# A change to a kernel

A Trainium2 kernel in Tile for eight cores. Each change is traced through the code before it is run; then its result is given, and at the end why.

## The inputs

From the reference program:

~~~python
D_MODEL = 1024
BATCH = 1
SEQ = 256
DEPTH = 2
N_META = 16
BLOCK = 128
WINDOW = 128
HEAD_DIM = 64
N_Q_HEADS = D_MODEL // HEAD_DIM
N_KV_HEADS = 4
Q_PER_KV = N_Q_HEADS // N_KV_HEADS
QKV_DIM = (N_Q_HEADS + 2 * N_KV_HEADS) * HEAD_DIM
RWKV_HEAD = 64
RWKV_HEADS = D_MODEL // RWKV_HEAD
DECAY_LORA = max(32, int(round(1.8 * D_MODEL ** 0.5 / 32)) * 32)
AAA_LORA = max(32, int(round(1.8 * D_MODEL ** 0.5 / 32)) * 32)
GATE_LORA = max(32, int(round(0.6 * D_MODEL ** 0.8 / 32)) * 32)
N_MIX = 6
D_FF = 7 * D_MODEL // 2
N_EXPERTS = 8
TOP_K = 2
N_ATTN = (DEPTH + 1) // 2
N_RWKV = DEPTH // 2
NORM_EPS = 1e-5
GN_EPS = 64e-5
kernel_name = 'hybrid_swa_sink_rwkv7_moe_meta'
~~~

The reference program's inputs, by name, type and shape, before any split over the cores:

~~~text
x: bfloat16 [1, 256, 1024]
meta_tokens: bfloat16 [16, 1024]
mixer_norm: bfloat16 [2, 1024]
ffn_norm: bfloat16 [2, 1024]
attn_w_qkv: bfloat16 [1, 1024, 1536]
attn_q_norm: bfloat16 [1, 64]
attn_k_norm: bfloat16 [1, 64]
attn_sinks: bfloat16 [1, 16]
attn_w_o: bfloat16 [1, 1024, 1024]
rwkv_mix: bfloat16 [1, 6, 1024]
rwkv_w0: bfloat16 [1, 1024]
rwkv_w1: bfloat16 [1, 1024, 64]
rwkv_w2: bfloat16 [1, 64, 1024]
rwkv_a0: bfloat16 [1, 1024]
rwkv_a1: bfloat16 [1, 1024, 64]
rwkv_a2: bfloat16 [1, 64, 1024]
rwkv_g1: bfloat16 [1, 1024, 160]
rwkv_g2: bfloat16 [1, 160, 1024]
rwkv_k_k: bfloat16 [1, 1024]
rwkv_k_a: bfloat16 [1, 1024]
rwkv_r_k: bfloat16 [1, 16, 64]
rwkv_w_r: bfloat16 [1, 1024, 1024]
rwkv_w_k: bfloat16 [1, 1024, 1024]
rwkv_w_v: bfloat16 [1, 1024, 1024]
rwkv_w_o: bfloat16 [1, 1024, 1024]
rwkv_gn_w: bfloat16 [1, 1024]
rwkv_gn_b: bfloat16 [1, 1024]
ffn_w_gate: bfloat16 [1, 1024, 3584]
ffn_w_up: bfloat16 [1, 1024, 3584]
ffn_w_down: bfloat16 [1, 3584, 1024]
moe_router: bfloat16 [1, 1024, 8]
moe_w_gate: bfloat16 [1, 8, 1024, 3584]
moe_w_up: bfloat16 [1, 8, 1024, 3584]
moe_w_down: bfloat16 [1, 8, 3584, 1024]
~~~

## The kernel

This version passes the check below. Parts that the changes do not touch are left out, as marked.

~~~python
import numpy as np
import concourse.bass as bass
import concourse.tile as tile
from concourse import mybir
BF = mybir.dt.bfloat16
F32 = mybir.dt.float32
F32R = mybir.dt.float32r
ALU = mybir.AluOpType
ACT = mybir.ActivationFunctionType
AX = mybir.AxisListType
S8 = ("core_a", "core_b", "hbm")
RG = [list(range(8))]
T = 272
NT = 256
EPS = 1e-5
GN_EPS = 64e-5
WN = (33, 30, 30, 30, 30, 24, 22, 20, 8)
# ... lines 18 to 23 stand in the diff
        "attn_w_o": (None, None, S8),
        "rwkv_w0": (None, S8),
        "rwkv_w2": (None, None, S8),
        "rwkv_a0": (None, S8),
        "rwkv_a2": (None, None, S8),
        "rwkv_g2": (None, None, S8),
        "rwkv_k_k": (None, S8),
        "rwkv_k_a": (None, S8),
        "rwkv_r_k": (None, S8, None),
        "rwkv_w_r": (None, None, S8),
        "rwkv_w_k": (None, None, S8),
        "rwkv_w_v": (None, None, S8),
        "rwkv_w_o": (None, None, S8),
# ... lines 37 to 45 left out
def _consts():
    ident = np.eye(128, dtype=np.float32)
# ... lines 48 to 50 left out
    for q0 in (0, 16, 144):
        qq = q + q0
        ok = (k <= qq) & ((k < 16) | ((qq - k) < 128))
        am.append(np.where(ok, 0.0, -1e30))
# ... lines 55 to 63 left out
    for s in (1, 2, 4, 8, 16, 32):
        lv.append(((l // (2 * s) == c // (2 * s)) & (l % (2 * s) >= s) & (c % (2 * s) < s)).astype(np.float32))
# ... lines 66 to 69 left out
    iota = np.broadcast_to(np.arange(1, C_ + 1, dtype=np.float32), (128, C_))
    return (ident, attn_mask, np.concatenate([blk, tri, hs, iota], 1), np.eye(8, dtype=np.float32), triu)
def kernel(tc, ins, outs):
    nc = tc.nc
    out = outs[0]
    pid = nc.partition_id()
# ... lines 76 to 83 left out
    cf_d = nc.inline_tensor(cf_np, name="cf_t")
# ... lines 85 to 87 left out
    with es:
        mw = es.enter_context(tc.sbuf_pool(name="mw", bufs=7))
        P = es.enter_context(tc.sbuf_pool(name="pers", bufs=1))
        PS = es.enter_context(tc.psum_pool(name="ps", bufs=8))
        PR = es.enter_context(tc.sbuf_pool(name="rw", bufs=1))
        LNEXP = "natural_log_exp_and_others"
        def after(later, earlier, sync=False):
            tc.add_manual_dep(later.ins, earlier.ins.name,
                              mybir.DependencyInfo(mybir.DependencyClass.Sync if sync else mybir.DependencyClass.NoSync, mybir.DependencyReason.DATA),
                              reason="order")
        def preload(after_inst=None):
            if after_inst is None:
                nc.scalar.preload_act_table_set(LNEXP)
            else:
                with tc.issue_after(after_inst.ins):
                    nc.scalar.preload_act_table_set(LNEXP)
        def ps(name, dt=F32):
            return PS.tile([128, 512 if dt == F32 else 1024], dt, tag="ps", name=name)
        def allgather(dst, src, pat):
            with tc.collective(replica_groups=RG, shared_outs=[dst], sems=1) as cc:
                (r,) = cc.sems
                inc = cc.remote_dma_broadcast_einops(dst, src, remote_sem=r, repeat=pat)
                cc.wait_inc(r, inc, acquire=[dst])
            return last_bcast()
# ... lines 112 to 120 left out
        SW = A.enter_context(tc.sbuf_pool(name="saw", bufs=1))
        A1 = ExitStack()
        SA = A1.enter_context(tc.sbuf_pool(name="sa", bufs=1))
# ... lines 124 to 129 left out
        W = ins["attn_w_qkv"][0]
        wqb = SA.tile([128, 8, 256], BF, name="wqb")
        KV0 = (pid // 2) * 64
        ident_s = P.tile([128, 128], BF, name="ident_s")
        cst = P.tile([128, NC_], BF, name="cst")
        nc.sync.dma_start(out=xt[:, 1, :], in_=ins["x"][0, 0:128, :])
        nc.scalar.dma_start(out=vrA[:, :], in_=flat(ins["mixer_norm"][0:1, :]))
        nc.sync.dma_start(out=xt[:, 2, :], in_=ins["x"][0, 128:256, :])
        nc.scalar.dma_start(out=ident_s[:], in_=id_d[:, :])
        nc.scalar.dma_start(out=xt[0:16, 0, :], in_=ins["meta_tokens"][:, :])
        nc.sync.dma_start(out=wqb[:, :, 0:128], in_=W[:, bass.ds(pid * 128, 128)].rearrange("(k p) c -> p k c", p=128))
        nc.sync.dma_start(out=wqb[:, :, 128:192], in_=W[:, bass.ds(KV0 + 1024, 64)].rearrange("(k p) c -> p k c", p=128))
        nc.sync.dma_start(out=wqb[:, :, 192:256], in_=W[:, bass.ds(KV0 + 1280, 64)].rearrange("(k p) c -> p k c", p=128))
        for i_, nm in enumerate(("attn_q_norm", "attn_k_norm")):
            nc.sync.dma_start(out=vrB[i_:i_ + 1, :].rearrange("a (b c) -> a b c", b=2), in_=ins[nm][0:1, :].unsqueeze(1).to_broadcast([1, 2, 64]))
        nc.sync.dma_start(out=cst[:], in_=cst_d[:, :])
        sink_b = SA.tile([128, 2], BF, name="sink_b")
        nc.sync.dma_start(out=sink_b[:], in_=ins["attn_sinks"][0].partition_broadcast(128))
# ... lines 148 to 153 left out
        wo = SW.tile([128, 8, 128], BF, name="wo")
        nc.sync.dma_start(out=wo[:], in_=ins["attn_w_o"][0].rearrange("(k p) c -> p k c", p=128))
# ... lines 156 to 161 left out
        vload(flat(ins["ffn_norm"][:, :]))
        wg = SW.tile([128, 8, 448], BF, name="wg")
        nc.sync.dma_start(out=wg[:], in_=ins["ffn_w_gate"][0].rearrange("(k p) c -> p k c", p=128))
        wu = SW.tile([128, 8, 448], BF, name="wu")
        nc.sync.dma_start(out=wu[:], in_=ins["ffn_w_up"][0].rearrange("(k p) c -> p k c", p=128))
        vload(flat(ins["mixer_norm"][1:2, :]))
        vload(flat(ins["rwkv_mix"][0]))
        vload(ins["rwkv_w0"][:, :])
        vload(ins["rwkv_a0"][:, :])
        vload(ins["rwkv_k_k"][:, :])
        vload(ins["rwkv_k_a"][:, :])
        vload(flat(ins["rwkv_r_k"][0]))
        vload(ins["rwkv_gn_w"][:, :])
        vload(ins["rwkv_gn_b"][:, :])
        NR = row
        wd = SW.tile([112, 4, 1024], BF, name="wd")
        nc.sync.dma_start(out=wd[:], in_=ins["ffn_w_down"][0].rearrange("(k p) c -> p k c", p=112))
# ... lines 179 to 184 stand in the diff
        wr = PR.tile([128, 8, RW], BF, name="wr")
# ... lines 186 to 207 stand in the diff
        NY = 2
        moe = {}
        def moe_tiles(g, mw):
            tg = mw.tile([128, 8, 256], BF, tag="mg", name=f"mg{g}")
            tu = mw.tile([128, 8, 256], BF, tag="mu", name=f"mu{g}")
            td = mw.tile([128, 2, 1024], BF, tag="md", name=f"md{g}")
            moe[g] = (tg, tu, td)
        for g in range(7):
            moe_tiles(g, mw)
        def moe_piece(g, w):
            t = moe[g][w]
            if w < 2:
                src = ins[("moe_w_gate", "moe_w_up")[w]][0, 0, :, g * 256:(g + 1) * 256]
            else:
                src = ins["moe_w_down"][0, 0, g * 256:(g + 1) * 256, :]
            return nc.sync.dma_start(out=t[:], in_=src.rearrange("(k p) c -> p k c", p=128))
        ident = ident_s[:]
# ... lines 225 to 230 left out
        iota = cst[:, o_ + 642:o_ + 642 + C_]
        ident_t = P.tile([128, 128], F32, name="ident_t")
        nc.gpsimd.tensor_copy(out=ident_t[:], in_=ident)
        ident_f = ident_t[:]
        ones = P.tile([128, 128], BF, name="ones")
        nc.vector.memset(ones[:], 1.0)
        oneF = P.tile([128, 128], F32, name="oneF")
        nc.gpsimd.memset(oneF[:], 1.0)
        epsc = P.tile([128, 5], F32, name="epsc")
        for i_, v_ in enumerate((1024.0 * EPS, 64.0 * EPS, GN_EPS, 0.0, 5.545177444479562)):
            nc.gpsimd.memset(epsc[:, i_:i_ + 1], v_)
        def rstd(dst, src, e, np_=128):
            nc.scalar.activation(out=dst, in_=src, func=ACT.Ln, bias=epsc[0:np_, e:e + 1])
            return nc.scalar.activation(out=dst, in_=dst, func=ACT.Exp, scale=-0.5)
        def warm(rhs, n):
            wp = ps("warm")
            for _ in range(n):
                nc.tensor.matmul(wp[:, 0:rhs.shape[-1]], ones[:], rhs, start=True, stop=True)
        warm(ones[:], WN[0])
        cpA = ps("cpA", BF)
        nc.tensor.transpose(cpA[:, 0:8], vrA[:, :], ident[0:8, 0:8])
# ... lines 252 to 257 left out
        def ssq_sq(h8, n, name, pool):
            sq = pool.tile([128, 8, n], BF, name=name + "_sq")
            anc = nc.vector.tensor_tensor(out=sq[:, 0:4, :], in0=h8[:, 0:4, :], in1=h8[:, 0:4, :], op=ALU.mult)
            nc.scalar.activation(out=sq[:, 4:8, :], in_=h8[:, 4:8, :], func=ACT.Square)
            return sq, anc
        def ssq_r(sq, n, name, pool):
            sp = ps(name + "_sp")
            for kt in range(8):
                nc.tensor.matmul(sp[:, 0:n], ones[:], sq[:, kt, :], start=(kt == 0), stop=(kt == 7))
# ... lines 267 to 271 left out
        for kt in range(8):
            tp = ps("xtp", BF)
            for b in (1, 2, 0):
                o, n = BL[b]
                nc.tensor.transpose(tp[:, o:o + n], xt[0:n, b, kt * 128:(kt + 1) * 128], ident[0:n, 0:n])
            if kt % 2:
                nc.scalar.activation(out=xT[:, kt, :], in_=tp[:, 0:T], func=ACT.Copy, scale=colA[:, kt:kt + 1])
            else:
                nc.vector.tensor_scalar(out=xT[:, kt, :], in0=tp[:, 0:T], scalar1=colA[:, kt:kt + 1], scalar2=None, op0=ALU.mult)
# ... lines 281 to 283 left out
        for b in (1, 2, 0):
            n = BL[b][1]
            nc.scalar.activation(out=junk[0:n, :], in_=xt[0:n, b, :], func=ACT.Square, accum_out=ss[0:n, b:b + 1])
# ... lines 287 to 289 left out
        nc.vector.tensor_scalar(out=e3[:], in0=ss[:], scalar1=64.0 * EPS, scalar2=65536.0 * EPS * EPS, op0=ALU.mult, op1=ALU.add)
# ... lines 291 to 294 left out
        def proj(i):
            qp = ps("qp")
            M_ = 128 if i < 2 else 64
            for kt in range(8):
                nc.tensor.matmul(qp[0:M_, 0:T], wq[:, kt, 128 * i:128 * i + M_], xT[:, kt, :], start=(kt == 0), stop=(kt == 7))
            qps.append(qp)
# ... lines 301 to 303 left out
        for i in range(2):
            q2 = SA.tile([128, T], BF, name=f"q2{i}")
            nc.scalar.activation(out=q2[:], in_=qps[i][:, 0:T], func=ACT.Square)
            q2s.append(q2)
        for i in range(2):
            np_ = ps("np")
            for b, (o, n) in enumerate(BL):
                nc.tensor.matmul(np_[:, o:o + n], e3[0:n, b:b + 1].to_broadcast([n, 128]), ident[0:n, 0:n], start=(b == 0), stop=False, skip_group_check=True)
            nps.append(np_)
# ... lines 313 to 315 left out
        nc.tensor.transpose(cpB[:, 0:2], vrB[:, :], ident[0:2, 0:2])
        nc.vector.tensor_scalar(out=gqk[:, 0:1], in0=cpB[:, 0:1], scalar1=1.0, scalar2=None, op0=ALU.mult)
        nc.vector.tensor_scalar(out=gqk[:, 1:2], in0=cpB[:, 1:2], scalar1=8.0, scalar2=None, op0=ALU.mult)
        for i in range(2):
            rq = SA.tile([128, T], F32, name=f"rq{i}")
            nc.scalar.activation(out=rq[:], in_=nps[i][:, 0:T], func=ACT.Ln)
            nc.scalar.activation(out=rq[:], in_=rq[:], func=ACT.Exp, scale=-0.5)
            q_ = SA.tile([128, T], F32R, name=f"qn{i}")
            nc.vector.scalar_tensor_tensor(out=q_[:], in0=qps[i][:, 0:T], scalar=gqk[:, i:i + 1], in1=rq[:], op0=ALU.mult, op1=ALU.mult)
            qn.append(q_)
# ... lines 326 to 329 left out
        for b, (o, n) in enumerate(BL):
            nc.tensor.transpose(vtp[0:n, 64 * b:64 * b + 64], vf[:, o:o + n], ident[0:64, 0:64])
# ... lines 332 to 336 left out
        for h in range(2):
# ... lines 338 to 342 left out
            for b in (2, 1, 0):
# ... lines 344 to 347 left out
                nc.vector.tensor_tensor_reduce(out=d["s", b][0:n, :], in0=sp[0:n, 0:KN[b]], in1=amask[0:n, b, 0:KN[b]], scale=1.0, scalar=sink[0:n, h:h + 1],
                                               op0=ALU.add, op1=ALU.max, accum_out=d["mc"][0:n, b:b + 1])
            d["nm"] = SA.tile([128, 3], F32, name=f"nm{h}")
            nc.vector.tensor_scalar(out=d["nm"][:], in0=d["mc"][:], scalar1=-1.0, scalar2=None, op0=ALU.mult)
        for h in range(2):
            d = hs_[h]
            for b in (2, 1, 0):
                n = BL[b][1]
                d["pe", b] = SA.tile([128, KN[b]], F32, name=f"pe{b}{h}")
                nc.scalar.activation(out=d["pe", b][0:n, :], in_=d["s", b][0:n, :], func=ACT.Exp, bias=d["nm"][0:n, b:b + 1], accum_out=d["lc"][0:n, b:b + 1])
            sk = SA.tile([128, 3], F32, name=f"sk{h}")
            nc.scalar.activation(out=sk[:], in_=d["nm"][:], func=ACT.Exp, bias=sink[:, h:h + 1])
            d["li"] = SA.tile([128, 3], F32, name=f"li{h}")
            nc.vector.tensor_tensor(out=d["li"][:], in0=d["lc"][:], in1=sk[:], op=ALU.add)
            nc.vector.reciprocal(out=d["li"][:], in_=d["li"][:])
        oTp = ps("oTp")
        for h in range(2):
            d = hs_[h]
            for b in (2, 1, 0):
# ... lines 367 to 369 left out
                tp = ps("ptp", BF)
                nb = b + 1
                for kb in range(nb):
                    ko, kn = BL[kb]
                    nc.tensor.transpose(tp[0:kn, kb * 128:kb * 128 + n], pb[0:n, ko:ko + kn], ident[0:n, 0:n])
                pt = SA.tile([128, 3, 128], BF, name=f"pt{b}{h}")
                d["pt", b] = pt
                nc.scalar.copy(out=pt[0:16, 0, 0:n], in_=tp[0:16, 0:n])
                if b:
                    nc.vector.tensor_copy(out=pt[:, 1:nb, 0:n], in_=tp[:, 128:128 * nb].rearrange("p (b q) -> p b q", q=128)[:, :, 0:n])
# ... lines 380 to 388 left out
        nc.tensor.transpose(cp[:, 0:NR], vr[0:NR, :], ident[0:NR, 0:NR])
        cols = P.tile([128, 88], F32, name="cols")
        nc.vector.tensor_copy(out=cols[:, 0:NR], in_=cp[:, 0:NR])
        g32 = P.tile([128, 24], F32, name="g32")
        nc.vector.tensor_scalar(out=g32[:], in0=cols[:, 0:24], scalar1=32.0, scalar2=None, op0=ALU.mult)
        G_F, G_M, G_R = (g32[:, 8 * i:8 * i + 8] for i in range(3))
        GMo = P.tile([128, 1], F32, name="GMo")
        nc.vector.tensor_copy(out=GMo[:], in_=g32[:, bass.ds(pid + 8, 1)])
        cb = P.tile([128, 6, 8], F32, name="cb")
        ca = P.tile([128, 6, 8], F32, name="ca")
        gr_b = G_R.unsqueeze(1).to_broadcast([128, 6, 8])
        nc.gpsimd.tensor_tensor(out=cb[:], in0=cols[:, 24:72].rearrange("p (m k) -> p m k", m=6), in1=gr_b, op=ALU.mult)
        nc.gpsimd.tensor_tensor(out=ca[:], in0=gr_b, in1=cb[:], op=ALU.subtract)
        der = P.tile([128, 4], F32, name="der")
# ... lines 403 to 411 stand in the diff
        hp_ = ps("hp_", BF)
        for b, (o, n) in enumerate(BL):
            nc.tensor.transpose(hp_[:, o:o + n], xo[0:n, b, :], ident[0:n, 0:n])
        h0 = SW.tile([128, T], F32, name="h0")
        nc.vector.tensor_copy(out=h0[:], in_=hp_[:, 0:T])
        A1.close()
        SA = A.enter_context(tc.sbuf_pool(name="sf", bufs=1, reuse_waits="tile"))
        oall = SA.tile([128, 8, T], BF, name="oall")
        allgather(oall[:], oT[:], "R p f -> S p R f")
        wra = PR.tile([128, 8, RW], BF, name="wra")
        wrb = wr
        units = []
        for o, n, mi in segs:
            for o2 in range(o, o + n, 64):
                for dst, cf_ in ((wra, ca), (wrb, cb)):
                    units.append((o2, min(64, o + n - o2), mi, dst, cf_))
        def scale(eng, u):
            o2, n2, mi, dst, cf_ = u
            return eng.tensor_tensor(out=dst[:, :, o2:o2 + n2], in0=wr[:, :, o2:o2 + n2], in1=bc(cf_[:, mi, :], 8, n2), op=ALU.mult)
# ... lines 431 to 437 stand in the diff
        h1i = nc.vector.tensor_tensor(out=h1[:], in0=ap_[:, 0:T], in1=h0[:], op=ALU.add)
        hall1 = SA.tile([128, 8, T], BF, name="hall1")
        ag2 = allgather(hall1[:], h1b[:], "R p f -> S p R f")
        pieces = [None] * 42
        def prefetch(lo, hi, anchor):
            for i_ in range(lo, hi):
                g_, w_ = divmod(i_, 3)
                d_ = moe_piece(g_, w_)
# ... lines 446 to 455 stand in the diff
            up = ps("up")
            for kt in range(8):
                nc.tensor.matmul(gp[0:112, 0:T], wg[:, kt, 112 * f:112 * f + 112], hall1[:, kt, :], start=(kt == 0), stop=(kt == 7))
            if f == 0:
                rF = ssq_r(sqF, T, "xf", SA)
            for kt in range(8):
                nc.tensor.matmul(up[0:112, 0:T], wu[:, kt, 112 * f:112 * f + 112], hall1[:, kt, :], start=(kt == 0), stop=(kt == 7))
            gs = SA.tile([112, T], F32, tag="gs", bufs=2, name="gs")
            nc.vector.tensor_tensor(out=gs[:], in0=gp[0:112, 0:T], in1=rF[0:112, :], op=ALU.mult)
# ... lines 465 to 475 stand in the diff
            for f in range(4):
                nc.tensor.matmul(dp[:, 0:T], wd[:, f, 128 * j:128 * j + 128], actT[:, f, :], start=(f == 0), stop=(f == 3))
            if j % 2:
                nc.scalar.copy(out=yb[:, j, :], in_=dp[:, 0:T])
            else:
# ... lines 481 to 490 stand in the diff
            nc.tensor.matmul(h2p[:, 0:T], ident, ya[:, r, :], start=(r == 0), stop=(r == 7))
        h2b = P.tile([128, T], BF, name="h2b")
        nc.vector.tensor_tensor(out=h2b[:], in0=h2p[:, 0:T], in1=h1[:], op=ALU.add)
        h2 = P.tile([128, T], F32, name="h2")
        nc.vector.tensor_tensor(out=h2[:], in0=h2p[:, 0:T], in1=h1[:], op=ALU.add)
        hall2 = P.tile([128, 8, T], BF, name="hall2")
        allgather(hall2[:], h2b[:], "R p f -> S p R f")
        A.close()
        mw2 = es.enter_context(tc.sbuf_pool(name="mw2", bufs=NX, reuse_waits="tile"))
        for g in range(7, 7 + NX):
# ... lines 501 to 509 stand in the diff
            return ap[:, 64 * c:64 * c + 64]
        def v5(ap):
            return ap.rearrange("p (c t) -> p c t", t=64)
        def b5(m, n=5):
            return m.unsqueeze(1).to_broadcast([128, n, 64])
        res = {}
        pp = {}
        def proj_mm(key, o, n, which, lo=0, hi=8):
            if lo == 0:
                pp[key, which] = ps("p%d" % which)
            p_ = pp[key, which]
            w_ = (wra, wrb)[which]
            for kt in range(lo, hi):
                nc.tensor.matmul(p_[0:n, 0:T], w_[:, kt, o:o + n], hall2[:, kt, :], start=(kt == 0), stop=(kt == 7))
        def proj_ev(key, n, eng):
# ... lines 525 to 528 left out
            eng.tensor_tensor(out=rs_[:, 1:T], in0=rs_[:, 1:T], in1=t2[0:n, 0:T - 1], op=ALU.add)
# ... lines 530 to 536 left out
        nc.scalar.activation(out=kq[:], in_=kr[:], func=ACT.Square, scale=cols[:, 74:75])
# ... lines 538 to 547 left out
        nc.scalar.activation(out=kinv[:], in_=kinv[:], func=ACT.Ln, scale=65536.0)
        kexp = nc.scalar.activation(out=kinv[:], in_=kinv[:], func=ACT.Exp, scale=-0.5, bias=epsc[:, 4:5])
# ... lines 550 to 553 left out
        after(nc.scalar.activation(out=lw[0:64, :], in_=res["lora"][0:64, :], func=ACT.Tanh), kexp)
        pw = ps("pw")
        nc.tensor.matmul(pw[:, 0:T], l2[0:64, :], lw[0:64, :], start=True, stop=True)
        pa = ps("pa")
        nc.tensor.matmul(pa[:, 0:T], l2[64:128, :], lw[64:128, :], start=True, stop=True)
# ... lines 559 to 565 left out
        nc.scalar.activation(out=thw[:], in_=pw[:, 0:T], func=ACT.Tanh, scale=0.5, bias=der[:, 0:1])
        tha = SB.tile([128, T], F32, name="tha")
        after(nc.scalar.activation(out=tha[:], in_=pa[:, 0:T], func=ACT.Tanh, scale=0.5, bias=der[:, 1:2]), kexp)
        lgw = SB.tile([128, TP], F32, name="lgw")
        nc.gpsimd.memset(lgw[:, 0:48], 0.0)
        nc.vector.tensor_scalar(out=lgw[:, 48:TP], in0=thw[:], scalar1=-0.5 * ED, scalar2=-0.5 * ED, op0=ALU.mult, op1=ALU.add)
# ... lines 572 to 575 left out
        nc.vector.tensor_tensor_scan(out=L[:], data0=smask[:].rearrange("p c t -> p (c t)"), data1=lgw[:], initial=0.0, op0=ALU.mult, op1=ALU.add)
        Em = SB.tile([128, TP], F32, name="Em")
        nc.scalar.activation(out=Em[:], in_=L[:], func=ACT.Exp, scale=-1.0)
# ... lines 579 to 581 left out
        at = SB.tile([128, TP], BF, name="at")
# ... lines 583 to 586 left out
        for t_ in (at, bt, ktl, vT):
            nc.gpsimd.memset(t_[:, 0:48], 0.0)
# ... lines 589 to 592 left out
        nc.vector.scalar_tensor_tensor(out=bv[:], in0=tha[:], scalar=1.0, in1=kp[:, 48:TP], op0=ALU.add, op1=ALU.mult)
# ... lines 594 to 608 left out
        nc.vector.tensor_tensor(out=v5(X0[:]), in0=v5(X0[:]), in1=b5(I64), op=ALU.add)
        XT0 = SB.tile([128, TP], BF, name="XT0")
        nc.vector.tensor_tensor(out=v5(XT0[:]), in0=v5(M[:]), in1=b5(LT1), op=ALU.mult)
        nc.vector.tensor_tensor(out=v5(XT0[:]), in0=v5(XT0[:]), in1=b5(I64), op=ALU.add)
        tok = {}
        def tokens(nm, src):
            tp = ps("tkp", BF)
            for h in H:
                for c in ALL:
                    nc.tensor.transpose(tp[h, 64 * c:64 * c + 64], src[h, 64 * c:64 * c + 64], ident[h, h])
            tt = SB.tile([128, TP], BF, name="tok_" + nm)
            nc.scalar.copy(out=tt[:], in_=tp[:, 0:TP])
            tok[nm] = tt
# ... lines 622 to 625 left out
        Af = SB.tile([128, NT], F32, name="Af")
        Bf = SB.tile([128, NT], F32, name="Bf")
        bon = SB.tile([128, NT], BF, name="bon")
        sg = SB.tile([128, T], BF, name="sg")
        sgb = SB.tile([32, T], BF, name="sgb")
        def fill0():
            kf = SB.tile([128, T], F32, name="kf")
            nc.vector.tensor_scalar(out=kf[:], in0=tha[:], scalar1=der[:, 2:3], scalar2=der[:, 3:4], op0=ALU.mult, op1=ALU.add)
# ... lines 634 to 649 left out
        def fill0c():
            proj_mm("g1b", 384, 32, 1, 4, 8)
            proj_ev("g1b", 32, nc.gpsimd)
            for dst, k_ in ((sg, "g1"), (sgb, "g1b")):
                n = dst.shape[0]
                th2 = SB.tile([n, T], F32, name="th2" + k_)
                tl_ = nc.scalar.activation(out=th2[:], in_=res[k_][:], func=ACT.Tanh, scale=0.5)
                after(tl_, kexp)
                nc.gpsimd.tensor_scalar(out=dst[:], in0=th2[:], scalar1=0.5, scalar2=0.5, op0=ALU.mult, op1=ALU.add)
        def fill2():
            nc.vector.scalar_tensor_tensor(out=bon[:], in0=res["r"][:, 16:T], scalar=cols[:, 76:77], in1=k2[:, 16:T], op0=ALU.mult, op1=ALU.mult)
            pr0 = pairs(Mak, tok["v"], ALL, "pR0")
            nc.scalar.copy(out=RA[:, :, 0:64], in_=v5(pr0[:, 0:TP]))
# ... lines 663 to 667 left out
        def fill4():
            pgf = ps("pgf")
            nc.tensor.matmul(pgf[:, 0:NT], g2a[:], sg[:, 16:T], start=True, stop=False)
            nc.tensor.matmul(pgf[:, 0:NT], g2b[:], sgb[:, 16:T], start=False, stop=True)
            pbn = ps("pbn")
            nc.tensor.matmul(pbn[:, 0:NT], blk, bon[:], start=True, stop=True)
            nc.vector.tensor_tensor(out=Bf[:], in0=res["v"][:, 16:T], in1=pbn[:, 0:NT], op=ALU.mult)
            nc.vector.scalar_tensor_tensor(out=Bf[:], in0=Bf[:], scalar=cols[:, 78:79], in1=pgf[:, 0:NT], op0=ALU.add, op1=ALU.mult)
            nc.scalar.activation(out=Af[:], in_=pgf[:, 0:NT], func=ACT.Copy, scale=cols[:, 77:78])
        k2 = fill0()
        HALF = [(0, 3), (3, 5)]
        lastx = [None]
        X = [X0[:, 64 * a:64 * b] for a, b in HALF]
        XT = [XT0[:, 64 * a:64 * b] for a, b in HALF]
        Mh = [M[:, 64 * a:64 * b] for a, b in HALF]
        fills = {3: fill2, 4: fill3, 5: fill4}
        for li in range(1, 6):
            Ys = []
            for q, (a, b) in enumerate(HALF):
                n = b - a
                py = pairs(Mh[q], X[q], range(n), "pY")
                Y = SB.tile([128, 64 * n], BF, tag=f"Yh{q}", bufs=2, name="Y")
                nc.vector.tensor_tensor(out=v5(Y[:]), in0=v5(py[:, 0:64 * n]), in1=b5(LV[li], n), op=ALU.mult)
                Ys.append(Y)
            nX, nXT = [], []
            for q, (a, b) in enumerate(HALF):
                n = b - a
                if li < 5:
                    px = pairs(XT[q], Ys[q], range(n), "pX")
                    Xn = SB.tile([128, 64 * n], BF, tag=f"Xh{q}", bufs=2, name="Xn")
                    nc.vector.tensor_tensor(out=Xn[:], in0=px[:, 0:64 * n], in1=X[q][:], op=ALU.add)
                    nX.append(Xn)
            for q, (a, b) in enumerate(HALF):
# ... lines 701 to 708 left out
                nc.scalar.copy(out=XTn[:], in_=pxt[:, 0:64 * n])
                nXT.append(XTn)
            X, XT = nX, nXT
# ... lines 712 to 718 left out
        for part, (a, b) in enumerate(HALF):
# ... lines 720 to 724 left out
            eng = nc.scalar.copy if part else nc.vector.tensor_copy
# ... lines 726 to 732 left out
        nc.vector.tensor_tensor(out=GT[:], in0=pg[:, 0:256].rearrange("p (c t) -> p c t", t=64), in1=b5(I64, 4), op=ALU.add)
# ... lines 734 to 744 left out
        for c in range(4):
# ... lines 746 to 751 left out
            Sn = SB.tile([128, 64], BF, name=f"S{c}")
            nc.vector.tensor_scalar(out=Sn[:], in0=pS[:, 0:64], scalar1=Epx[:, c, 64:65], scalar2=None, op0=ALU.mult)
            Sts.append(Sn)
# ... lines 755 to 757 left out
            if c == 0:
# ... lines 759 to 762 left out
                nc.vector.tensor_tensor(out=QT[:, 64:TP], in0=pq[:, 64:TP], in1=rtl[:, 64:TP], op=ALU.add)
                for c_ in range(1, 5):
# ... lines 765 to 768 left out
                    pO.append(po_)
        rst = SB.tile([128, 4], F32, name="rst")
        yg = SB.tile([128, 4, 64], BF, name="yg")
        yT = SB.tile([128, NT], BF, name="yT")
        yt1 = SB.tile([128, NT], F32, name="yt1")
        def finish_chunks(lo, hi):
            rstd(rst[:, lo:hi], gmv[:, lo:hi, 1], 2)
            cs = slice(64 * lo, 64 * hi)
            for c in range(lo, hi):
                nc.vector.tensor_scalar(out=yg[:, c, :], in0=pO[c][:, 0:64], scalar1=gmv[:, c, 0:1], scalar2=rst[:, c:c + 1], op0=ALU.subtract, op1=ALU.mult)
            pyt = ps("pyt", BF)
            for c in range(lo, hi):
                for h in H:
                    nc.tensor.transpose(pyt[h, 64 * c:64 * c + 64], yg[h, c, :], ident[h, h])
            nc.vector.tensor_tensor(out=yt1[:, cs], in0=pyt[:, cs], in1=Af[:, cs], op=ALU.mult)
            nc.vector.tensor_tensor(out=yT[:, cs], in0=yt1[:, cs], in1=Bf[:, cs], op=ALU.add)
        stats(3)
        finish_chunks(0, 3)
        finish_chunks(3, 4)
# ... lines 788 to 811 stand in the diff
        for g in range(7 + NX, 7 + NX + NY):
            moe_tiles(g, mw3)
# ... lines 814 to 840 stand in the diff
        nc.tensor.matmul(cump[:, 0:2], triu, so[:, 0:2], start=True, stop=False, skip_group_check=True)
        nc.tensor.matmul(cump[:, 1:2], oneF[:], so[:, 0:1], start=False, stop=True, skip_group_check=True)
        rs = SC.tile([128, 2], F32, name="rs")
# ... lines 844 to 850 stand in the diff
        ya3 = SC.tile([C_, 8, 128], BF, name="ya3")
        ot = SC.tile([128, 2, 128], BF, name="ot")
        oa = SC.tile([128, 2, 8, 128], BF, name="oa")
        def dispatch(s_):
            if s_:
                nc.vector.tensor_scalar(out=cum[:], in0=cum[:], scalar1=-float(C_), scalar2=None, op0=ALU.add)
                nc.vector.tensor_scalar(out=st["ca"][:], in0=st["ca"][:], scalar1=-float(C_), scalar2=None, op0=ALU.add)
            for b in range(2):
                nc.vector.tensor_scalar(out=Pt[:, b, :], in0=iota, scalar1=cum[:, b:b + 1], scalar2=rs[:, b:b + 1], op0=ALU.is_equal, op1=ALU.mult)
            for hf in range(2):
                xg = ps("xg")
# ... lines 862 to 868 stand in the diff
        yT3 = SC.tile([128, 8, C_], BF, name="yT3")
        nc.gpsimd.memset(yT3[:, :, CS:C_], 0.0)
        def experts(XG, mid, C_):
            yacc = [PS.tile([128, 512], F32, tag="ps", name=f"yacc{j}") for j in range(2)]
            def gateup(g, split):
                tg, tu, td = moe[g]
                gp = ps("mgp")
                fs = [(0,), (1,)] if split else [(0, 1)]
                for fl in fs:
                    n = len(fl)
                    for i_, w_ in enumerate((tg, tu)):
                        for f in fl:
                            o = C_ * (2 * i_ + f)
                            for kt in range(8):
                                nc.tensor.matmul(gp[:, o:o + C_], w_[:, kt, 128 * f:128 * f + 128], XG[:, kt, 0:C_], start=(kt == 0), stop=(kt == 7))
                    a, b = C_ * fl[0], C_ * (fl[-1] + 1)
                    th = SC.tile([128, 2 * C_], F32, tag="mth", bufs=2, name="mth")
                    nc.scalar.activation(out=th[:, a:b], in_=gp[:, a:b], func=ACT.Tanh, scale=0.5)
                    gs = SC.tile([128, 2 * C_], F32, tag="mgs", bufs=2, name="mgs")
                    nc.vector.scalar_tensor_tensor(out=gs[:, a:b], in0=th[:, a:b], scalar=1.0, in1=gp[:, a:b], op0=ALU.add, op1=ALU.mult)
                    nc.vector.tensor_tensor(out=act3[:, 2 * g + fl[0]:2 * g + fl[0] + n, 0:C_], in0=gs[:, a:b].rearrange("p (f c) -> p f c", f=n), in1=gp[:, 2 * C_ + a:2 * C_ + b].rearrange("p (f c) -> p f c", f=n), op=ALU.mult)
            def down(g):
                td = moe[g][2]
                for f in range(2):
                    for j in range(8):
                        ft = 2 * g + f
                        nc.tensor.matmul(yacc[j // 4][:, C_ * (j % 4):C_ * (j % 4) + C_], td[:, f, 128 * j:128 * j + 128], act3[:, ft, 0:C_], start=(ft == 0 and j % 4 == 0), stop=(ft == 27), skip_group_check=True)
# ... lines 896 to 905 left out
            for j in range(2):
                (nc.vector.tensor_copy if j == 0 else nc.scalar.copy)(out=yT3[:, 4 * j:4 * j + 4, 0:C_], in_=yacc[j][:, 0:4 * C_].rearrange("p (k c) -> p k c", k=4))
        def exchange():
            for hf in range(2):
                tp = ps("ytp", BF)
                for j in range(4):
                    nc.tensor.transpose(tp[0:C_, 128 * j:128 * j + 128], yT3[:, 4 * hf + j, :], ident)
                (nc.vector.tensor_copy if hf == 0 else nc.scalar.copy)(out=yb3[:, 4 * hf:4 * hf + 4, :], in_=tp[0:C_, 0:512].rearrange("p (k c) -> p k c", k=4))
            alltoall(ya3[:], yb3[:], "R p S f -> S p R f")
            return ya3
        st = {}
        sel = SC.tile([128, 2, 8], F32, name="sel")
        lg = SC.tile([128, 2, 8], F32, name="lg")
        ee = SC.tile([128, 2, 8], F32, name="ee")
# ... lines 920 to 928 stand in the diff
        def gates0():
            for b in range(2):
                nc.vector.tensor_scalar(out=sel[:, b, :], in0=plv[:, b, :], scalar1=m8[:, b, 1:2], scalar2=None, op0=ALU.is_ge)
            cn = ps("cnt")
# ... lines 933 to 942 stand in the diff
            nc.vector.tensor_scalar(out=sm[:, :, 1:2], in0=sm[:, :, 1:2], scalar1=2.0, scalar2=2.0, op0=ALU.mult, op1=ALU.add)
            nc.vector.reciprocal(out=sm[:, :, 2:3], in_=sm[:, :, 1:2])
            nc.vector.tensor_tensor(out=gg[:], in0=ee[:], in1=sm[:, :, 2:3].to_broadcast([128, 2, 8]), op=ALU.mult)
            nc.vector.tensor_tensor(out=gg[:], in0=gg[:], in1=sel[:], op=ALU.mult)
        def gates2():
            cp_ = ps("cumA")
            sf = sel[:].rearrange("p b e -> p (b e)")
# ... lines 950 to 959 stand in the diff
                    nc.vector.tensor_scalar(out=st["Pg"][:, e, b, :], in0=iota, scalar1=st["ca"][:, b, e:e + 1], scalar2=st["gg"][:, b, e:e + 1], op0=ALU.is_equal, op1=ALU.mult)
        def onehots_slot(q):
            tp = ps("pgt", BF)
            for e4 in range(4):
                for b in range(2):
                    nc.tensor.transpose(tp[0:C_, 128 * (2 * e4 + b):128 * (2 * e4 + b) + 128], st["Pg"][:, 4 * q + e4, b, :], ident)
            nc.scalar.copy(out=st["PgT"][:, 4 * q:4 * q + 4, :, :], in_=tp[0:C_, :].rearrange("p (e b t) -> p e b t", e=4, b=2))
        def combine(PgT, ya3, base, keep):
            warm(XG0[:, 0, :], WN[7])
            pf = ps("pf")
            for b in range(2):
# ... lines 971 to 979 stand in the diff
            for b in range(2):
                (nc.sync if b else nc.scalar).dma_start(out=out[0, 128 * b:128 * b + 128, :], in_=oa[:, b, :, :].rearrange("p r f -> p (r f)"))
        def mid(g):
            if g == 1:
                gates1()
            if g == 2:
                gates2()
            if 3 <= g <= 6:
                onehots_tok(2 * g - 6, 2 * g - 4)
            if g in (8, 9):
# ... lines 990 to 993 left out
        def first(n):
            experts(XG0, mid, n)
            emit(combine(st["PgT"], exchange(), st["h3t"], n > CS))
        with tc.If(nmax <= CS) as cmp:
            first(CS)
        with cmp.Else():
            first(C_)
            with tc.If(nmax > C_):
                for s_ in (1, 2):
# ... lines 1003 to 1006 left out
                    experts(XG, None, C_)
# ... lines 1008 to 1011 left out
                    ot = combine(st["PgT"], ya3, st["h3t"], True)
                emit(ot)
~~~

## The check

Each version is built for the chip and then run in the instruction-level simulator with its race detector on. The run must end, and the outputs must be finite and agree with the reference within bounds. A version can fail by a data race, a semaphore race, a deadlock, NaN or inf, wrong values, a read of memory that it has not written, or a refusal by the build. The simulator fills memory that was never written with NaN and refuses most reads of bytes that still belong to an earlier tile. Tile gives a tile its slot at its first write; tiles of one tag take their slots in the order in which the code first writes them, while other ready work may be reordered; a deadlock over slots is found when the kernel is built.

## Change 1, to the kernel above

~~~diff
--- before.py
+++ after.py
@@ -18,6 +18,9 @@
 ED = 0.6065306597126334
 C_ = 96
 CS = 80
+NP0 = 4
+UD = 3
+UP = 11
 def input_shard_spec():
     return {
         "attn_sinks": (None, S8),
@@ -179,6 +182,7 @@
         onehot = P.tile([128, 8], F32, name="onehot")
         nc.sync.dma_start(out=onehot[:], in_=eye8_d[bass.ds(pid, 1), :].to_broadcast([128, 8]))
         lates = []
+        lates1 = []
         def late(**kw):
             lates.append(kw)
         RW = 128 * 3 + 64 + 64 + 160
@@ -186,22 +190,28 @@
         off = 0
         segs = []
         for nm, n, mi in (("rwkv_w_k", 128, 2), ("rwkv_w1", 64, 1), ("rwkv_a1", 64, 4), ("rwkv_g1", 160, 5), ("rwkv_w_v", 128, 3), ("rwkv_w_r", 128, 0)):
-            late(out=wr[:, :, off:off + n], in_=ins[nm][0].rearrange("(k p) c -> p k c", p=128))
+            kw = dict(out=wr[:, :, off:off + n], in_=ins[nm][0].rearrange("(k p) c -> p k c", p=128))
+            if mi in (1, 2):
+                nc.sync.dma_start(**kw)
+            elif mi == 4:
+                lates1.append(kw)
+            else:
+                late(**kw)
             segs.append((off, n, mi))
             off += n
         l2 = P.tile([128, 128], BF, name="l2")
-        late(out=l2[0:64, :], in_=ins["rwkv_w2"][0])
-        late(out=l2[64:128, :], in_=ins["rwkv_a2"][0])
+        lates1.append(dict(out=l2[0:64, :], in_=ins["rwkv_w2"][0]))
+        lates1.append(dict(out=l2[64:128, :], in_=ins["rwkv_a2"][0]))
         g2a = P.tile([128, 128], BF, name="g2a")
         late(out=g2a[:], in_=ins["rwkv_g2"][0, 0:128, :])
         g2b = P.tile([32, 128], BF, name="g2b")
         late(out=g2b[:], in_=ins["rwkv_g2"][0, 128:160, :])
-        wo2 = P.tile([128, 8, 128], BF, name="wo2")
-        late(out=wo2[:], in_=ins["rwkv_w_o"][0].rearrange("(k p) c -> p k c", p=128))
+        wo2 = P.tile([128, 8, 136], BF, name="wo2")
+        late(out=wo2[:, :, 0:128], in_=ins["rwkv_w_o"][0].rearrange("(k p) c -> p k c", p=128))
         rt = P.tile([128, 8, 8], BF, name="rt")
-        late(out=rt[:], in_=ins["moe_router"][0].rearrange("(k p) e -> p k e", p=128))
+        lates1.append(dict(out=rt[:], in_=ins["moe_router"][0].rearrange("(k p) e -> p k e", p=128)))
         cf = P.tile([128, 128], F32, name="cf")
-        late(out=cf[:], in_=cf_d[:, :])
+        lates1.append(dict(out=cf[:], in_=cf_d[:, :]))
         triu = cf[:]
         NG = 14
         NX = 1
@@ -403,9 +413,9 @@
         nc.gpsimd.tensor_scalar(out=der[:, 0:2], in0=cols[:, 72:74], scalar1=0.5, scalar2=None, op0=ALU.mult)
         nc.gpsimd.tensor_scalar(out=der[:, 2:3], in0=cols[:, 75:76], scalar1=0.5, scalar2=None, op0=ALU.mult)
         nc.gpsimd.tensor_scalar(out=der[:, 3:4], in0=cols[:, 75:76], scalar1=-0.5, scalar2=1.0, op0=ALU.mult, op1=ALU.add)
-        for t_ in (wg, wu):
-            for kt in range(8):
-                nc.vector.tensor_scalar(out=t_[:, kt, :], in0=t_[:, kt, :], scalar1=G_F[:, kt:kt + 1], scalar2=None, op0=ALU.mult)
+        for kt in range(8):
+            nc.vector.tensor_scalar(out=wg[:, kt, :], in0=wg[:, kt, :], scalar1=G_F[:, kt:kt + 1], scalar2=None, op0=ALU.mult)
+            nc.scalar.activation(out=wu[:, kt, :], in_=wu[:, kt, :], func=ACT.Copy, scale=G_F[:, kt:kt + 1])
         xo = SA.tile([128, 3, 128], BF, name="xo")
         nc.vector.tensor_copy(out=xo[:, 1:3, :], in_=xt[:, 1:3, bass.ds(pid * 128, 128)])
         nc.vector.tensor_copy(out=xo[0:16, 0, :], in_=xt[0:16, 0, bass.ds(pid * 128, 128)])
@@ -431,7 +441,10 @@
         warm(oT[:, 0:128], WN[1])
         ap_ = ps("ap")
         for kt in range(8):
-            nc.tensor.matmul(ap_[:, 0:T], wo[:, kt, :], oall[:, kt, :], start=(kt == 0), stop=(kt == 7))
+            mi = nc.tensor.matmul(ap_[:, 0:T], wo[:, kt, :], oall[:, kt, :], start=(kt == 0), stop=(kt == 7))
+            api = mi if kt == 0 else api
+        for kw in lates1:
+            after(nc.sync.dma_start(**kw), api, True)
         h1b = SA.tile([128, T], BF, name="h1b")
         nc.vector.tensor_tensor(out=h1b[:], in0=ap_[:, 0:T], in1=h0[:], op=ALU.add)
         h1 = SA.tile([128, T], F32, name="h1")
@@ -446,10 +459,12 @@
                 if anchor is not None:
                     after(d_, anchor, True)
         warm(h1b[:, 0:128], WN[2])
+        for u in units[:UD]:
+            after(scale(nc.vector, u), h1i)
         sqF, anc = ssq_sq(hall1, T, "xf", SA)
         for kw in lates:
             after(nc.sync.dma_start(**kw), anc, True)
-        prefetch(0, 2, anc)
+        prefetch(0, NP0, anc)
         actT = SA.tile([112, 4, T], BF, name="actT")
         for f in range(4):
             gp = ps("gp")
@@ -465,11 +480,18 @@
             th = SA.tile([112, T], F32, tag="th", bufs=2, name="th")
             tl = nc.scalar.activation(out=th[:], in_=gs[:], func=ACT.Tanh, scale=0.5)
             us = SA.tile([112, T], F32, tag="us", bufs=2, name="us")
-            nc.vector.scalar_tensor_tensor(out=us[:], in0=up[0:112, 0:T], scalar=0.5, in1=rF[0:112, :], op0=ALU.mult, op1=ALU.mult)
+            nc.vector.scalar_tensor_tensor(out=us[:], in0=gs[:], scalar=0.5, in1=rF[0:112, :], op0=ALU.mult, op1=ALU.mult)
             gu = SA.tile([112, T], F32, tag="gu", bufs=2, name="gu")
-            nc.vector.tensor_tensor(out=gu[:], in0=gs[:], in1=us[:], op=ALU.mult)
-            nc.vector.scalar_tensor_tensor(out=actT[:, f, :], in0=th[:], scalar=1.0, in1=gu[:], op0=ALU.add, op1=ALU.mult)
+            nc.vector.scalar_tensor_tensor(out=gu[:], in0=th[:], scalar=1.0, in1=us[:], op0=ALU.add, op1=ALU.mult)
+            nc.vector.tensor_tensor(out=actT[:, f, :], in0=up[0:112, 0:T], in1=gu[:], op=ALU.mult)
         preload(tl)
+        rtg = P.tile([128, 8], F32, name="rtg")
+        rthl = P.tile([128, 16], BF, name="rthl")
+        dg = SA.tile([128, 128], F32, name="dg")
+        nc.vector.tensor_scalar(out=rtg[:], in0=rt[:, bass.ds(pid, 1), :].rearrange("p a e -> p (a e)"), scalar1=GMo[:, 0:1], scalar2=None, op0=ALU.mult)
+        nc.vector.tensor_copy(out=rthl[:, 0:8], in_=rtg[:])
+        nc.vector.tensor_tensor(out=rthl[:, 8:16], in0=rtg[:], in1=rthl[:, 0:8], op=ALU.subtract)
+        nc.gpsimd.tensor_scalar(out=dg[:], in0=ident_f, scalar1=GMo[:, 0:1], scalar2=None, op0=ALU.mult)
         yb = SA.tile([128, 8, T], BF, name="yb")
         for j in range(8):
             dp = ps("dp")
@@ -481,10 +503,25 @@
                 ybi = nc.vector.tensor_copy(out=yb[:, j, :], in_=dp[:, 0:T])
         ya = SA.tile([128, 8, T], BF, name="ya")
         alltoall(ya[:], yb[:], "R p S f -> S p R f")
-        for u in units[:14]:
+        for u in units[UD:UD + UP]:
             scale(nc.gpsimd, u)
-        for u in units[14:]:
+        for u in units[UD + UP:]:
             after(scale(nc.vector, u), ybi)
+        wtp = ps("wtp", BF)
+        for kt in range(8):
+            nc.tensor.transpose(wtp[:, 128 * kt:128 * kt + 128], wo2[:, kt, 0:128], ident)
+        wo2T = SA.tile([128, 1024], BF, name="wo2T")
+        nc.scalar.copy(out=wo2T[:, 0:512], in_=wtp[:, 0:512])
+        nc.scalar.copy(out=wo2T[:, 512:1024], in_=wtp[:, 512:1024])
+        gBp = ps("gBp")
+        nc.tensor.matmul(gBp[:, 0:128], oneF[:], dg[:], start=True, stop=True)
+        gB = P.tile([128, 128], F32, name="gB")
+        nc.scalar.copy(out=gB[:], in_=gBp[:, 0:128])
+        wlp = ps("wlp")
+        for kt in range(8):
+            nc.tensor.matmul(wlp[:, 16 * kt:16 * kt + 16], wo2T[:, 128 * kt:128 * kt + 128], rthl[:], start=True, stop=True)
+        wlv = wlp[:, 0:128].rearrange("p (k h e) -> p k h e", k=8, h=2)
+        wli = nc.vector.tensor_tensor(out=wo2[:, :, 128:136], in0=wlv[:, :, 0, :], in1=wlv[:, :, 1, :], op=ALU.add)
         warm(yb[:, 7, 0:128], WN[3])
         h2p = ps("h2p")
         for r in range(8):
@@ -501,9 +538,15 @@
             moe_tiles(g, mw2)
         B = ExitStack()
         SB = B.enter_context(tc.sbuf_pool(name="sb", bufs=1, reuse_waits="tile"))
+        h2x = P.tile([128, 2, 136], F32, name="h2x")
+        h2tp = ps("h2tp")
+        for b in range(2):
+            nc.tensor.transpose(h2tp[:, 136 * b:136 * b + 128], h2[:, 16 + 128 * b:144 + 128 * b], ident_f)
+            nc.tensor.matmul(h2tp[:, 136 * b + 128:136 * b + 136], h2[:, 16 + 128 * b:144 + 128 * b], rtg[:], start=True, stop=True)
+        nc.scalar.copy(out=h2x[:], in_=h2tp[:, 0:272].rearrange("p (b f) -> p b f", b=2))
         warm(h2b[:, 0:128], WN[4])
         sqR, anc = ssq_sq(hall2, T, "xr", SB)
-        prefetch(2, 21, anc)
+        prefetch(NP0, 21, anc)
         TP = 320
         H = [slice(0, 64), slice(64, 128)]
         def c64(ap, c):
@@ -788,24 +831,25 @@
         yall = SB.tile([128, 8, NT], BF, name="yall")
         allgather(yall[:], yT[:], "R p f -> S p R f")
         warm(yT[:, 0:128], WN[5])
-        h3p = ps("h3p")
-        for kt in range(8):
-            mi = nc.tensor.matmul(h3p[:, 0:NT], wo2[:, kt, :], yall[:, kt, :], start=(kt == 0), stop=(kt == 7))
-            if kt == 0:
-                prefetch(21, 22, mi)
-        h3 = P.tile([128, NT], F32, name="h3")
-        nc.vector.tensor_tensor(out=h3[:], in0=h3p[:, 0:NT], in1=h2[:, 16:T], op=ALU.add)
-        h3q = P.tile([128, NT], BF, name="h3q")
-        nc.scalar.activation(out=h3q[:], in_=h3[:], func=ACT.Square)
-        h3b = P.tile([128, NT + 2], BF, name="h3b")
-        nc.vector.tensor_scalar(out=h3b[:, 0:NT], in0=h3[:], scalar1=GMo[:, 0:1], scalar2=None, op0=ALU.mult)
-        warm(yall[:, 0, 0:128], WN[8])
-        sp3 = ps("sp3")
+        h3x = P.tile([128, 2, 136], F32, name="h3x")
+        pay = P.tile([128, 2, 146], BF, name="pay")
+        nc.gpsimd.memset(pay[:, :, 144:146], 0.0)
+        ssq3 = P.tile([128, 2], F32, name="ssq3")
+        h3j = SB.tile([128, 128], F32, name="h3j")
         for b in range(2):
-            nc.tensor.matmul(sp3[:, b:b + 1], h3q[:, 128 * b:128 * b + 128], ones[:, 0:1], start=True, stop=True)
-        nc.vector.tensor_copy(out=h3b[:, NT:NT + 2], in_=sp3[:, 0:2])
-        h3all = P.tile([128, 8, NT + 2], BF, name="h3all")
-        allgather(h3all[:], h3b[:], "R p f -> S p R f")
+            h3p = ps("h3p")
+            for kt in range(8):
+                mi = nc.tensor.matmul(h3p[:, 0:136], yall[:, kt, 128 * b:128 * b + 128], wo2[:, kt, :], start=(kt == 0), stop=(kt == 7))
+                if b == 0 and kt == 0:
+                    prefetch(21, 22, mi)
+            nc.vector.tensor_tensor(out=h3x[:, b, :], in0=h3p[:, 0:136], in1=h2x[:, b, :], op=ALU.add)
+            nc.scalar.activation(out=h3j[:], in_=h3x[:, b, 0:128], func=ACT.Square, accum_out=ssq3[:, b:b + 1])
+            nc.vector.tensor_tensor(out=pay[:, b, 0:128], in0=h3x[:, b, 0:128], in1=gB[:], op=ALU.mult)
+        nc.scalar.copy(out=pay[:, :, 144:145].rearrange("p b o -> p (b o)"), in_=ssq3[:])
+        nc.vector.tensor_copy(out=pay[:, :, 128:136], in_=h3x[:, :, 128:136])
+        nc.vector.tensor_tensor(out=pay[:, :, 136:144], in0=h3x[:, :, 128:136], in1=pay[:, :, 128:136], op=ALU.subtract)
+        h3all = P.tile([128, 8, 2, 146], BF, name="h3all")
+        allgather(h3all[:].rearrange("p r b f -> p r (b f)"), pay[:].rearrange("p b f -> p (b f)"), "R p f -> S p R f")
         B.close()
         SC = es.enter_context(tc.sbuf_pool(name="sc", bufs=1, reuse_waits="tile"))
         mw3 = es.enter_context(tc.sbuf_pool(name="mw3", bufs=NY, reuse_waits="tile"))
@@ -814,27 +858,16 @@
         for g in range(7 + NX + NY, NG):
             moe[g] = moe[g - 7 - NX - NY]
         rc = SC.tile([128, 2], F32, name="rc")
-        rci = nc.vector.tensor_reduce(out=rc[:], in_=h3all[:, :, NT:NT + 2].rearrange("p r b -> p b r"), axis=AX.X, op=ALU.add)
+        rci = nc.vector.tensor_reduce(out=rc[:], in_=h3all[:, :, :, 144:145].rearrange("p r b o -> p b (r o)"), axis=AX.X, op=ALU.add)
         prefetch(22, 3 * (7 + NX + NY), rci)
         rstd(rc[:], rc[:], 0)
-        warm(h3b[:, 0:128], WN[6])
-        pl = ps("pl")
-        for b in range(2):
-            for kt in range(8):
-                nc.tensor.matmul(pl[:, 8 * b:8 * b + 8], h3all[:, kt, 128 * b:128 * b + 128], rt[:, kt, :], start=(kt == 0), stop=(kt == 7))
-        plv = pl[:, 0:16].rearrange("p (b e) -> p b e", b=2)
-        utok = SC.tile([128, 2, 1024], BF, name="utok")
-        def utrans(b):
-            tp = ps("utp", BF)
-            for kt in range(8):
-                nc.tensor.transpose(tp[:, 128 * kt:128 * kt + 128], h3all[:, kt, 128 * b:128 * b + 128], ident)
-            nc.scalar.copy(out=utok[:, b, 0:512], in_=tp[:, 0:512])
-            nc.scalar.copy(out=utok[:, b, 512:1024], in_=tp[:, 512:1024])
-        utrans(0)
+        warm(pay[:, 0, 0:128], WN[6])
+        plv = SC.tile([128, 2, 8], F32, name="plv")
         m8 = SC.tile([128, 2, 8], F32, name="m8")
         so = SC.tile([128, 2], F32, name="so")
         soj = SC.tile([128, 2, 8], F32, name="soj")
         for b in range(2):
+            nc.vector.tensor_reduce(out=plv[:, b, :], in_=h3all[:, :, b, 128:144].rearrange("p r (h e) -> p e r h", h=2), axis=AX.XY, op=ALU.add)
             nc.vector.max(out=m8[:, b, :], in_=plv[:, b, :])
             nc.vector.scalar_tensor_tensor(out=soj[:, b, :], in0=plv[:, b, :], scalar=m8[:, b, 1:2], in1=onehot[:], op0=ALU.is_ge, op1=ALU.mult, accum_out=so[:, b:b + 1])
         cump = ps("cump")
@@ -844,7 +877,6 @@
         nc.vector.tensor_tensor(out=rs[:], in0=so[:], in1=rc[:], op=ALU.mult)
         cum = SC.tile([128, 2], F32, name="cum")
         nc.vector.tensor_copy(out=cum[:], in_=cump[:, 0:2])
-        utrans(1)
         Pt = SC.tile([128, 2, C_], BF, name="Pt")
         XG = SC.tile([128, 8, C_], BF, name="XG")
         yb3 = SC.tile([C_, 8, 128], BF, name="yb3")
@@ -862,7 +894,7 @@
                 for k4 in range(4):
                     kt = 4 * hf + k4
                     for b in range(2):
-                        nc.tensor.matmul(xg[:, C_ * k4:C_ * k4 + C_], utok[:, b, 128 * kt:128 * kt + 128], Pt[:, b, :], start=(b == 0), stop=(b == 1))
+                        nc.tensor.matmul(xg[:, C_ * k4:C_ * k4 + C_], h3all[:, kt, b, 0:128], Pt[:, b, :], start=(b == 0), stop=(b == 1))
                 (nc.vector.tensor_copy if hf == 0 else nc.scalar.copy)(out=XG[:, 4 * hf:4 * hf + 4, :], in_=xg[:, 0:4 * C_].rearrange("p (k c) -> p k c", k=4))
             return XG
         act3 = SC.tile([128, 28, C_], BF, name="act3")
@@ -920,9 +952,8 @@
         sm = SC.tile([128, 2, 3], F32, name="sm")
         gg = SC.tile([128, 2, 8], F32, name="gg")
         ca_ = SC.tile([128, 2, 8], F32, name="ca_")
-        pls = SC.tile([128, 2, 8], F32, name="pls")
         nm_ = SC.tile([128, 1], mybir.dt.int32, name="nm_")
-        h3t = SC.tile([128, 2, 128], F32, name="h3t")
+        h3t = h3x[:, :, 0:128]
         st.update(gg=gg, ca=ca_, sel=sel, n=nm_, h3t=h3t)
         st["Pg"] = SC.tile([128, 8, 2, C_], BF, name="Pg")
         st["PgT"] = SC.tile([C_, 8, 2, 128], BF, name="PgT")
@@ -933,10 +964,9 @@
             for b in range(2):
                 nc.tensor.matmul(cn[:, 0:8], oneF[:], sel[:, b, :], start=(b == 0), stop=(b == 1))
             nc.vector.tensor_reduce(out=nm_[:], in_=cn[:, 0:8], axis=AX.X, op=ALU.max)
-            nc.vector.tensor_copy(out=pls[:], in_=plv)
         def gates1():
             for b in range(2):
-                nc.vector.tensor_scalar(out=lg[:, b, :], in0=pls[:, b, :], scalar1=m8[:, b, 0:1], scalar2=rc[:, b:b + 1], op0=ALU.subtract, op1=ALU.mult)
+                nc.vector.tensor_scalar(out=lg[:, b, :], in0=plv[:, b, :], scalar1=m8[:, b, 0:1], scalar2=rc[:, b:b + 1], op0=ALU.subtract, op1=ALU.mult)
                 nc.vector.tensor_scalar(out=sm[:, b, 0:1], in0=m8[:, b, 1:2], scalar1=m8[:, b, 0:1], scalar2=rc[:, b:b + 1], op0=ALU.subtract, op1=ALU.mult)
             nc.scalar.activation(out=ee[:], in_=lg[:], func=ACT.Exp)
             nc.scalar.activation(out=sm[:, :, 1:2], in_=sm[:, :, 0:1], func=ACT.Exp)
@@ -950,10 +980,6 @@
             nc.tensor.matmul(cp_[:, 0:16], triu, sf, start=True, stop=False, skip_group_check=True)
             nc.tensor.matmul(cp_[:, 8:16], oneF[:], sf[:, 0:8], start=False, stop=True, skip_group_check=True)
             nc.vector.tensor_copy(out=ca_[:], in_=cp_[:, 0:16].rearrange("p (b e) -> p b e", b=2))
-            tp = ps("h3tp")
-            for b in range(2):
-                nc.tensor.transpose(tp[:, 128 * b:128 * b + 128], h3[:, 128 * b:128 * b + 128], ident_f)
-            nc.scalar.copy(out=h3t[:], in_=tp[:, 0:256].rearrange("p (b f) -> p b f", b=2))
         def onehots_tok(lo, hi):
             for e in range(lo, hi):
                 for b in range(2):
@@ -971,9 +997,9 @@
                 for e in range(8):
                     nc.tensor.matmul(pf[:, 128 * b:128 * b + 128], PgT[:, e, b, :], ya3[:, e, :], start=(e == 0), stop=(e == 7))
             pv = pf[:, 0:256].rearrange("p (b f) -> p b f", b=2)
-            nc.vector.tensor_tensor(out=ot[:], in0=pv, in1=base[:], op=ALU.add)
+            nc.vector.tensor_tensor(out=ot[:], in0=pv, in1=base, op=ALU.add)
             if keep:
-                nc.vector.tensor_tensor(out=base[:], in0=pv, in1=base[:], op=ALU.add)
+                nc.vector.tensor_tensor(out=base, in0=pv, in1=base, op=ALU.add)
             return ot
         def emit(ot):
             allgather(oa[:], ot[:], "R p b f -> S p b R f")
~~~

### Trace

**Step 1. The hunks in order.**
- Constants: `NP0 = 4`, `UD = 3`, `UP = 11`.
- Loads: `rwkv_w_k` and `rwkv_w1` are loaded at once. `rwkv_a1`, `l2`, `rt` and `cf` go to `lates1`. `wo2` becomes [128, 8, 136].
- `wu` is scaled on ScalarE.
- `lates1` is issued behind the first `ap_` matmul.
- Three scale units move to VectorE, and the first prefetch becomes 0 to 4.
- The gate product is reordered. `rtg`, `rthl` and `dg` are new.
- `wtp`, `gBp` and `wlp` take "ps" slots. `wo2T` and `gB` are new, and `wo2[:, :, 128:136]` is written.
- `h2x` is built through `h2tp`.
- `h3` is computed token-major in `h3x`. `pay` and `h3all` have 146 columns per token block.
- `pl` and `utok` go. `plv` becomes an SBUF tile, dispatch reads `h3all`, `h3t` becomes a view of `h3x`, and `base[:]` becomes `base`.

**Step 2. Does a moved load reach a reader too late, or close a cycle?** `lates1` DMAs wait for `api`, the kt = 0 matmul, which needs `wo` and `oall`. `wo` is loaded near the start by its own sync DMA, so `api` needs nothing from `lates1`. The readers are `rtg` for `rt`, `pw` and `pa` for `l2`, `cump` and `cumA` for `cf`, and the `rwkv_a1` scale units. All stand later in the code, and Tile orders them by data. `lates` waits on `anc`, which needs `hall1`. That chain runs forward too.

**Step 3. Scale units.** The segments 128, 64, 64, 160, 128, 128 give 2+1+1+3+2+2 = 11 pieces, so 22 units. `units[:3]` is (0,wra), (0,wrb), (64,wra), all in `rwkv_w_k`, which is loaded early. `wrb = wr`, so (0,wrb) overwrites columns that (0,wra) has already read. GpSimd takes 3 to 13, beginning with (64,wrb), which writes what (64,wra) on VectorE read; that write-after-read crosses engines and Tile tracks it. Units 14 to 21 stay on VectorE. Every unit runs once.

**Step 4. Prefetch.** Pieces 0 to 3, then 4 to 20, then 21, then 22 to 29. Piece 3 is `moe[1]`, w 0, and seven slots exist per tag. Piece 21 is `moe[7]` in `mw2`, allocated before it. No piece is skipped.

**Step 5. Gate arithmetic.** `gs` = gp·rF, `us` = 0.5·gs·rF, `gu` = (th+1)·us, `actT` = up·gu. This equals the old product. Only `up` lies in PSUM in the last line. `wu` in place with `ACT.Copy` and a [128,1] scale is an ordinary ScalarE form.

**Step 6. Weight extension.** `wtp` holds 8·128 bf16 = 2048 bytes, one bank. The transpose of `wo2[:, kt, 0:128]` puts own features on partitions. `wlp[:, 16*kt:16*kt+16]` is then W_o block kt times `rthl`: kt 0 uses 0:16, kt 3 uses 48:64, kt 7 uses 112:128. Each group is a single matmul with start and stop. Clearing the bank's bits, by the Trainium skill's PSUM page, leaves the other columns' data, so nothing is lost. `wo2` columns 0:128 come from the DMA and 128:136 from `wli`, so each byte is written before `h3p`.

**Step 7. Is the `wli` operand pair legal?** The line is `in0=wlv[:, :, 0, :], in1=wlv[:, :, 1, :]`, and `wlv` is a view of `wlp`. Both inputs are PSUM. The PSUM page of the Trainium skill allows a VectorE instruction one PSUM tensor input; given two, trn2 reads the second as zeros and reports no error. So this breaks a stated rule. The page names no refusal for it.

What is lost if the second reads as zero is the low half of `rthl`, `rtg - bf16(rtg)`, at most about 2^-8 of each router weight. The result is rounded to bf16 in `wo2` in any case, at the same relative size. The `h2` part, the larger path, uses full fp32 `rtg` in `h2tp`. The effect is then a small change in one term of the logits, comparable with the rounding already present. The printed lines do not show whether the build refuses the form, so this stays a live risk.

**Step 8. `gB` and `h2x`.** `dg` is the identity scaled per partition by `GMo`; ones^T·dg puts g[f] in column f on every partition. `h2tp` holds transposes at 0:128 and 136:264 and logits at 128:136 and 264:272, 1088 bytes of one bank. The lhsT `h2[:, 16+128b:144+128b]` and `rtg` are both fp32. No group accumulates across instructions. Columns 16 to 272 match the T = 272 width of `h2`.

**Step 9. `h3x` and `pay`.** `h3p[:, 0:136]` is yall^T·wo2: tokens on partitions, 128 features and 8 partial logits. The kt loop is one group per tile, and each b has its own "ps" tile. Adding `h2x[:, b, :]` gives both the residual and its logits; one input is PSUM. `pay` columns: 0:128 features, 128:136 high logits, 136:144 low logits, 144 ssq, 145 zero. The GpSimd memset of 144:146 overlaps the ScalarE copy into 144:145; both are tracked writes in code order. No byte of `pay` remains unwritten. `h3all` per rank is 2·146 = 292, equal to the source row.

**Step 10. Views with size-1 dims.** `"p b o -> p (b o)"` at o = 1 has b step 146; `"p r b o -> p b (r o)"` has r step 292. Each merged dim still has a single step, so the access is expressible.

**Step 11. Consumers.** `rc` sums column 144 over eight ranks; ssq was carried in bf16 before too. `plv` reduces view (p, e, r, h) over r and h: 16 values into each e, fp32 output. Its scale equals the old `pl`: features times `GMo` times router, before `rc`. `gates0` and `gates1` read the same SBUF tile, so the `pls` copy is not needed. `h3all[:, kt, b, 0:128]` has tokens on partitions, exactly the old `utok` block. `h3t` is fp32 token-major, written before `combine`; `base` is already an access pattern. The printed callers of `combine` pass `st["h3t"]`.

**Step 12. PSUM slots and space.** `wtp`, `gBp`, `wlp`, `h2tp` are each read soon after their writes by ScalarE or VectorE, and none holds a slot while a later one is awaited. `wtp` waits on the `wo2` DMA, which depends only on `anc`. The old `pl`, held while `utp` and `cump` ran, is gone. In `pers` the additions are 8144 bytes and the removals 6180; SC shrinks by `utok` and `h3t`. The total cannot be formed from the printed lines, and the growth is small.

**Step 13. Weighing.** The one rule broken is the double PSUM read at `wli`. On the chip's stated behaviour it costs only the low correction term, so finite values near the reference should follow. A refusal by the build is the next likeliest result. No cycle, race or unwritten read appears. The riskiest new access otherwise is `wo2[:, :, 128:136]` in `h3p`, closed by the `wli` write. The forecast is a pass, with real doubt at that line.

Verdict before the run: it passes the check (chance of passing: 60 in 100).

### Result

The version was refused by the build.

~~~text
AssertionError: tensor_tensor: in0 and in1 cannot both be in PSUM; an instruction reads at most one non-scalar input from PSUM (copy one to SBUF first)
~~~

## Trying a fix

Step 7 found this fault: `wli` gives `in0=wlv[:, :, 0, :]` and `in1=wlv[:, :, 1, :]`, both views of the PSUM tile `wlp`, and the message refuses exactly that pair. One half has to reach the add from SBUF, so a ScalarE copy of the low half supplies `in1`.

~~~diff
--- before.py
+++ after.py
@@ -522,5 +522,7 @@
             nc.tensor.matmul(wlp[:, 16 * kt:16 * kt + 16], wo2T[:, 128 * kt:128 * kt + 128], rthl[:], start=True, stop=True)
         wlv = wlp[:, 0:128].rearrange("p (k h e) -> p k h e", k=8, h=2)
-        wli = nc.vector.tensor_tensor(out=wo2[:, :, 128:136], in0=wlv[:, :, 0, :], in1=wlv[:, :, 1, :], op=ALU.add)
+        wls = SA.tile([128, 8, 8], F32, name="wls")
+        nc.scalar.copy(out=wls[:], in_=wlv[:, :, 1, :])
+        wli = nc.vector.tensor_tensor(out=wo2[:, :, 128:136], in0=wlv[:, :, 0, :], in1=wls[:], op=ALU.add)
         warm(yb[:, 7, 0:128], WN[3])
         h2p = ps("h2p")
~~~

With `wls` in SBUF the add reads one PSUM input, and the sum of both halves stays as intended. No other printed line pairs two PSUM tensors. `wls` adds 256 bytes per partition to `SA`. The refusal came while the code was being traced, so a later fault may still be hidden: the space total, the four-dimensional reduce into `plv`, or rounding of the logits that changes an expert choice. A pass is more likely than not. Chance of passing: 72 in 100.

The patched version passed the check.

The run confirms that the refusal is gone and that the check finds nothing further; the patched version was not run on a chip. The patch cures the fault and keeps the sum of both halves. It gives up nothing of the change, at the price of one more ScalarE copy before `wli` and 256 bytes in `SA`. Copying the high half, `wlv[:, :, 0, :]`, instead would do as well.

## Why change 1 failed

The deciding rule is that a VectorE instruction takes at most one non-scalar input from PSUM. It is the build's own, and the PSUM page of the Trainium skill states the same limit. A rearranged view stays in the memory of its tile, and the builder asserts as the instruction is made, so no schedule or value matters. Before the change the router weights went straight from `rt` into the `pl` matmuls, so there were no two halves in PSUM to add.

On a chip. The build refuses this version, so no program exists and nothing reaches a chip.

The trace in hindsight. Step 7 found the line and the broken rule. It went wrong in what followed. It noted that "The page names no refusal for it", estimated the numerical loss, and left the build as "a live risk"; step 13 then forecast a pass. That assumed an operand form which a skill page forbids would reach the simulator. The check's own text lists "a refusal by the build" as a failure, and the memory of both inputs was settled before any run.

Recounted, other figures hold: 22 units, 2048 bytes for `wtp`, 1088 for `h2tp`, and in `pers` 8144 bytes added against 6180 removed. Step 9 says no byte of `pay` remains unwritten, and its columns bear that out. The patched version, which leaves those parts as they are, passed.

To carry over. When a change adds a VectorE instruction with two tensor inputs, such as `tensor_tensor` or `scalar_tensor_tensor`, or moves an input of one, trace both inputs through their views to the pool that made the tile. At most one may lie in PSUM, whatever the size of the numerical effect; a [P, 1] scalar operand does not count. For `tensor_tensor` the build refuses two, as the message shows.
